# A change to a kernel

A Trainium2 kernel in Tile for eight cores. Each change is traced through the code before it is run; then its result is given, and at the end why.

## The reference

~~~python
import math
import jax, jax.numpy as jnp
from jax import lax
import numpy as np
D_MODEL = 1024
BATCH = 1
SEQ = 256
DEPTH = 2
N_EVEN = (DEPTH + 1) // 2
N_ODD = DEPTH // 2
D_FF = 2816
N_MOD = 9
EPS = 1e-6
ATT_HEADS = 4
ATT_QK_DIM = 64
ATT_V_DIM = 2 * ATT_QK_DIM
QK_COLS = ATT_HEADS * 2 * ATT_QK_DIM
ATT_WIDTH = ATT_HEADS * ATT_V_DIM
Q_BLOCK = 128
POOL_WINDOWS = (2, 4, 8, 16)
POOL_GROUPS = len(POOL_WINDOWS)
POOL_WIDTH = D_MODEL // 2
POOL_GROUP_DIM = POOL_WIDTH // POOL_GROUPS
AB_IN_WIDTH = 2 * QK_COLS + ATT_WIDTH + POOL_WIDTH
MIX_WIDTH = ATT_WIDTH + POOL_WIDTH
CONV_WIDTH = D_MODEL
CONV_K = 3
kernel_name = "hybrid_diffattn_pool_shortconv_macaron_adaln"
def rmsnorm(x, g):
    xf = x.astype(jnp.float32)
    y = xf * lax.rsqrt(jnp.mean(xf * xf, axis=-1, keepdims=True) + EPS)
    return (y * g.astype(jnp.float32)).astype(x.dtype)
def modulated_norm(x, g, shift, scale):
    return rmsnorm(x, g) * (1 + scale) + shift
def swiglu(h, wg, wu, wd):
    return (jax.nn.silu(h @ wg) * (h @ wu)) @ wd
def diff_attention(q1, q2, k1, k2, v, lam):
    b, h, s, _ = q1.shape
    nb = s // Q_BLOCK
    scale = ATT_QK_DIM ** -0.5
    kpos = jnp.arange(s)
    def blocks(q):
        return q.reshape(b, h, nb, Q_BLOCK, q.shape[-1]).transpose(2, 0, 1, 3, 4)
    def one_block(args):
        qa, qb, i = args
        qpos = i * Q_BLOCK + jnp.arange(Q_BLOCK)
        mask = kpos[None, :] <= qpos[:, None]
        def probs(q, k):
            sc = jnp.einsum('bhqd,bhkd->bhqk', q, k).astype(jnp.float32) * scale
            sc = jnp.where(mask, sc, -jnp.inf)
            return jax.nn.softmax(sc, axis=-1)
        w = probs(qa, k1) - lam * probs(qb, k2)
        return jnp.einsum('bhqk,bhkd->bhqd', w.astype(v.dtype), v)
    out = lax.map(one_block, (blocks(q1), blocks(q2), jnp.arange(nb)))
    return out.transpose(1, 2, 0, 3, 4).reshape(b, h, s, v.shape[-1])
def multiscale_pool(u, pool_w, pool_scale):
    b, s, _ = u.shape
    uf = u.astype(jnp.float32).reshape(b, s, POOL_GROUPS, POOL_GROUP_DIM)
    cs = jnp.cumsum(uf, axis=1)
    t = jnp.arange(s)
    outs = []
    for g, w in enumerate(POOL_WINDOWS):
        csg = cs[:, :, g]
        lagged = jnp.pad(csg, ((0, 0), (w, 0), (0, 0)))[:, :s]
        cnt = jnp.minimum(t + 1, w).astype(jnp.float32)[None, :, None]
        outs.append((csg - lagged) / cnt - uf[:, :, g])
    d = jnp.stack(outs, axis=2)
    y = jnp.einsum('bsgc,gcd->bsgd', d, pool_w.astype(jnp.float32))
    y = y.reshape(b, s, POOL_WIDTH) * pool_scale.astype(jnp.float32)
    return y.astype(u.dtype)
def attn_pool_mixer(h, layer_idx, w_in, qk_g, lq1, lk1, lq2, lk2, subln_g, pool_w, pool_scale, w_out):
    b, s, _ = h.shape
    proj = h @ w_in
    q, k, v, u = jnp.split(proj, [QK_COLS, 2 * QK_COLS, 2 * QK_COLS + ATT_WIDTH], axis=-1)
    q = rmsnorm(q.reshape(b, s, ATT_HEADS, 2, ATT_QK_DIM), qk_g[0]).transpose(0, 2, 3, 1, 4)
    k = rmsnorm(k.reshape(b, s, ATT_HEADS, 2, ATT_QK_DIM), qk_g[1]).transpose(0, 2, 3, 1, 4)
    v = v.reshape(b, s, ATT_HEADS, ATT_V_DIM).transpose(0, 2, 1, 3)
    lam_init = 0.8 - 0.6 * math.exp(-0.3 * layer_idx)
    f32 = jnp.float32
    lam = (jnp.exp(jnp.sum(lq1.astype(f32) * lk1.astype(f32)))
           - jnp.exp(jnp.sum(lq2.astype(f32) * lk2.astype(f32))) + lam_init)
    o = diff_attention(q[:, :, 0], q[:, :, 1], k[:, :, 0], k[:, :, 1], v, lam)
    o = rmsnorm(o, subln_g) * (1 - lam_init)
    o = o.transpose(0, 2, 1, 3).reshape(b, s, ATT_WIDTH)
    p = multiscale_pool(u, pool_w, pool_scale)
    return jnp.concatenate([o, p], axis=-1) @ w_out
def short_conv_mixer(h, w_in, conv_w, w_out):
    b_gate, c_gate, xin = jnp.split(h @ w_in, 3, axis=-1)
    v = c_gate * xin
    s = v.shape[1]
    vp = jnp.pad(v, ((0, 0), (CONV_K - 1, 0), (0, 0)))
    y = conv_w[0] * vp[:, 0:s]
    for j in range(1, CONV_K):
        y = y + conv_w[j] * vp[:, j:j + s]
    return (b_gate * y) @ w_out
def setup_float32(seed: int = 0) -> dict:
    key = jax.random.key(0)
    ks = jax.random.split(key, 24)
    f32 = jnp.float32
    def nrm(k, shape, scale):
        return jax.random.normal(k, shape, f32) * scale
    D = D_MODEL
    return {
        "x": nrm(ks[0], (BATCH, SEQ, D), 1.0),
        "c": nrm(ks[1], (BATCH, D), 1.0),
        "norm_g": 1.0 + nrm(ks[2], (DEPTH, 3, D), 0.05),
        "w_ada": nrm(ks[3], (DEPTH, D, N_MOD * D), D ** -0.5),
        "b_ada": nrm(ks[4], (DEPTH, N_MOD * D), 0.02),
        "ffn_wg": nrm(ks[5], (DEPTH, 2, D, D_FF), D ** -0.5),
        "ffn_wu": nrm(ks[6], (DEPTH, 2, D, D_FF), D ** -0.5),
        "ffn_wd": nrm(ks[7], (DEPTH, 2, D_FF, D), D_FF ** -0.5),
        "w_in_ab": nrm(ks[8], (N_EVEN, D, AB_IN_WIDTH), D ** -0.5),
        "qk_norm_g": 1.0 + nrm(ks[9], (N_EVEN, 2, ATT_QK_DIM), 0.05),
        "lambda_q1": nrm(ks[10], (N_EVEN, ATT_QK_DIM), 0.1),
        "lambda_k1": nrm(ks[11], (N_EVEN, ATT_QK_DIM), 0.1),
        "lambda_q2": nrm(ks[12], (N_EVEN, ATT_QK_DIM), 0.1),
        "lambda_k2": nrm(ks[13], (N_EVEN, ATT_QK_DIM), 0.1),
        "subln_g": 1.0 + nrm(ks[14], (N_EVEN, ATT_V_DIM), 0.05),
        "pool_w": nrm(ks[15], (N_EVEN, POOL_GROUPS, POOL_GROUP_DIM, POOL_GROUP_DIM), POOL_GROUP_DIM ** -0.5),
        "pool_scale": 1.0 + nrm(ks[16], (N_EVEN, POOL_WIDTH), 0.1),
        "w_out_ab": nrm(ks[17], (N_EVEN, MIX_WIDTH, D), MIX_WIDTH ** -0.5),
        "w_in_c": nrm(ks[18], (N_ODD, D, 3 * CONV_WIDTH), D ** -0.5),
        "conv_w": nrm(ks[19], (N_ODD, CONV_K, CONV_WIDTH), CONV_K ** -0.5),
        "w_out_c": nrm(ks[20], (N_ODD, CONV_WIDTH, D), CONV_WIDTH ** -0.5),
    }
def reference_float32(x, c, norm_g, w_ada, b_ada, ffn_wg, ffn_wu, ffn_wd, w_in_ab, qk_norm_g,
              lambda_q1, lambda_k1, lambda_q2, lambda_k2, subln_g, pool_w, pool_scale,
              w_out_ab, w_in_c, conv_w, w_out_c):
    b = x.shape[0]
    c_act = jax.nn.silu(c)
    for l in range(DEPTH):
        mod = (c_act @ w_ada[l] + b_ada[l]).reshape(b, N_MOD, 1, D_MODEL)
        sh1, sc1, g1, sh2, sc2, g2, sh3, sc3, g3 = [mod[:, i] for i in range(N_MOD)]
        h = modulated_norm(x, norm_g[l, 0], sh1, sc1)
        x = x + 0.5 * g1 * swiglu(h, ffn_wg[l, 0], ffn_wu[l, 0], ffn_wd[l, 0])
        h = modulated_norm(x, norm_g[l, 1], sh2, sc2)
        if l % 2 == 0:
            e = l // 2
            m = attn_pool_mixer(h, l, w_in_ab[e], qk_norm_g[e], lambda_q1[e], lambda_k1[e],
                                lambda_q2[e], lambda_k2[e], subln_g[e], pool_w[e],
                                pool_scale[e], w_out_ab[e])
        else:
            o = l // 2
            m = short_conv_mixer(h, w_in_c[o], conv_w[o], w_out_c[o])
        x = x + g2 * m
        h = modulated_norm(x, norm_g[l, 2], sh3, sc3)
        x = x + 0.5 * g3 * swiglu(h, ffn_wg[l, 1], ffn_wu[l, 1], ffn_wd[l, 1])
    return x
_drawn_inputs = setup_float32
def setup_float32(seed=0):
    import zlib
    import numpy as np
    out = dict(_drawn_inputs(seed))
    spreads = {}
    factors = {'qk_norm_g': 4.14, 'lambda_q1': 8.0, 'lambda_q2': 3.016, 'subln_g': 2.844}
    for name, (base, spread) in spreads.items():
        noise = np.random.default_rng([zlib.crc32(name.encode()), seed]).standard_normal(out[name].shape)
        drawn = base * np.exp(spread * noise) if base else spread * noise
        out[name] = __import__('jax').numpy.asarray(drawn.astype(out[name].dtype))
    for name, factor in factors.items():
        out[name] = (out[name] * factor).astype(out[name].dtype)
    return out
def setup_inputs():
    return {k: jnp.asarray(v).astype(jnp.bfloat16) for k, v in setup_float32(0).items()}
def reference(**inputs):
    out = reference_float32(**{k: v.astype(jnp.float32) for k, v in inputs.items()})
    return jax.tree.map(lambda v: v.astype(jnp.bfloat16), out)
~~~

## The kernel

This version passes the check below. Parts that the changes do not touch are left out, as marked.

~~~python
import math
import numpy as np
import ml_dtypes
import concourse.bass as bass
from concourse import mybir
BF = mybir.dt.bfloat16
F32 = mybir.dt.float32
ALU = mybir.AluOpType
AF = mybir.ActivationFunctionType
AX = mybir.AxisListType
GROUPS = [list(range(8))]
ALL = ("core_a", "core_b", "hbm")
EPS = 1e-6
LAM_INIT = 0.8 - 0.6 * math.exp(-0.3 * 0)
NEG = -1e30
ENG = mybir.EngineType
C_MASK, C_MSA, C_MSB, C_MPB, C_BLK, C_STK, C_END = 0, 256, 320, 384, 448, 576, 640
def _const_tables():
    tab = np.zeros((8, 128, C_END), np.float32)
    p = np.arange(128)[:, None]
    for pid in range(8):
# ... lines 22 to 25 left out
        tab[pid, :, C_MASK + 128:C_MASK + 256] = np.where(c <= tq, 0.0, NEG)
# ... lines 27 to 29 left out
        tab[pid, :, C_MSA:C_MSA + 64] = np.where(win, 1.0 / np.minimum(t + 1, w), 0.0) - (p == t)
        tab[pid, :, C_MSB:C_MSB + 64] = np.where(win, 1.0 / w, 0.0) - (p == t)
        tab[pid, :, C_MPB:C_MPB + 64] = np.where(p - 128 > t - w, 1.0 / w, 0.0)
        tab[pid, :, C_BLK:C_BLK + 128] = (p // 64) == (c // 64)
        tab[pid, :, C_STK:C_STK + 64] = (p % 64) == i
    return tab.astype(ml_dtypes.bfloat16), np.eye(128).astype(ml_dtypes.bfloat16)
# ... lines 36 to 48 left out
def kernel(tc, ins, outs):
# ... lines 50 to 52 left out
    j64 = (nc.vector.partition_id() % 2) * 64
# ... lines 54 to 56 left out
    with tc.sbuf_pool(name="wt", bufs=1) as W, tc.sbuf_pool(name="sb", bufs=2) as S, \
            tc.psum_pool(name="pu", bufs=3) as PU, tc.psum_pool(name="pd", bufs=1) as PD, \
            tc.psum_pool(name="pm", bufs=3) as PM, \
            tc.manual_schedule(engines={ENG.PE, ENG.DVE, ENG.Activation, ENG.Pool, ENG.SP}):
        V, A, T = nc.vector, nc.scalar, nc.tensor
        mm = T.matmul
# ... lines 63 to 81 left out
        def p_dn(l, f):
            for k in range(3):
                rows = 128 if k < 2 else 96
                piece(0.78, wd[l, f][0:rows, k, :], ins["ffn_wd"][l, f, k * 128:k * 128 + rows])
        def p_ada(l, i0, i1):
            for i in range(i0, i1):
                piece(0.78, wa[l][:, i * 1024:i * 1024 + 1024],
                      ins["w_ada"][l, bass.ds(pid * 128, 128), i * 1024:i * 1024 + 1024])
# ... lines 90 to 97 left out
        for ci in (1, 0, 2, 3):
            p_sq((wqk if ci < 2 else wvu)[:, :, ci % 2, :], wab[:, :, ci, bass.ds(h128, 128)])
# ... lines 100 to 110 left out
        for ci in (1, 2, 0):
            p_sq(wc[:, :, ci, :], wcv[:, :, ci, bass.ds(pid * 128, 128)])
# ... lines 113 to 116 left out
        def feed(depth):
            ds = []
            for i, (t, out, in_) in enumerate(pieces):
                d = ld(out=out, in_=in_)
                k = 4 if i < 10 else depth
                if len(ds) >= k:
                    tc.add_manual_dep(d.ins, ds[-k].ins.name, sync_dep, reason="load pacing")
                ds.append(d)
        ad = A.dma_start
# ... lines 126 to 138 left out
        pd(out=pr1[0:18, :], in_=ins["b_ada"].rearrange("l (i m p) -> (l i) (m p)", i=9, m=8)[:, bass.ds(gpid * 128, 128)])
        w0c = W.tile([128, 8, 2, 128], BF, name="w0c")
        w0v = ins["w_ada"][0].rearrange("(p t) (i m n) -> p t i (m n)", t=8, i=9, m=8)
        for i in range(2):
            ld(out=w0c[:, :, i, :], in_=w0v[:, :, i, bass.ds(pid * 128, 128)])
# ... lines 144 to 147 left out
        tab = W.tile([128, C_END], BF, name="tab")
        pieces.insert(4, (0.05, ccol[:], ins["c"].rearrange("o p -> p o")[bass.ds(pid * 128, 128), :]))
        pieces.insert(11, (0.4, tab[:], tab_d[bass.ds(pid, 1), :, :].rearrange("o p f -> (o p) f")))
# ... lines 151 to 157 left out
        feed(3)
        ident = idt[:]
        blk = tab[:, C_BLK:C_BLK + 128]
        wide = W.tile([128, 512], BF, name="wide")
        V.memset(wide[:], 1.0)
        ones = wide[:, 0:128]
        def warm(dst, n):
            d = dst.rearrange("p a b -> p (a b)") if len(dst.shape) == 3 else dst
            for _ in range(n):
                mm(d, ones, wide[:, 0:d.shape[1]], start=True, stop=True)
        negh = W.tile([128, 1], F32, name="negh")
# ... lines 169 to 174 stand in the diff
        V.memset(coef[:], 1.0)
        class Exchange:
            def __init__(self, stream, dsts):
                self.cm = tc.collective(replica_groups=GROUPS, shared_outs=dsts, sems=len(dsts), stream=stream)
                self.cc, self.i = self.cm.__enter__(), 0
            def send(self, dst, src, kind, pattern):
                r = self.cc.sems[self.i]
                self.i += 1
                inc = self.cc.remote_dma_broadcast_einops(dst, src, remote_sem=r, **{kind: pattern})
                self.cc.wait_inc(r, inc, acquire=[dst])
                if self.i == len(self.cc.sems):
# ... lines 186 to 194 left out
        spin = PU.tile([128, 512], F32, tag="u", name="spin")
        warm(spin[:], 8)
        cf = W.tile([128, 9], F32, name="cf")
        A.activation(cf[:, 0:8], c8[:], AF.Silu)
        chl = W.tile([128, 9, 2], BF, name="chl")
        split((chl[:, 0:8, 0], chl[:, 0:8, 1]), cf[:, 0:8])
        par = W.tile([128, 64], F32, name="par")
        identf = W.tile([128, 128], F32, name="identf")
        pt_ps = PM.tile([128, 32], BF, tag="m")
        x32 = W.tile([128, 2, 128], F32, name="x32")
        xps = [PM.tile([128, 128], BF, tag="m", name="xp") for hb in range(2)]
        for hb in range(2):
            T.transpose(xps[hb][:], xr[:, hb, :], ident)
            V.tensor_copy(x32[:, hb, :], xps[hb][:])
        V.tensor_copy(identf[:], ident)
        T.transpose(pt_ps[:], pr1[:], ident[0:32, 0:32])
        V.tensor_copy(par[:, 0:32], pt_ps[:])
        modv = [W.tile([128, 9], F32, name=f"modv{l}") for l in range(2)]
        avec, gvec, shv = {}, {}, {}
        def derive(l, i0, i1, tmp):
            def v0():
                V.tensor_tensor(modv[l][:, i0:i1], tmp, par[:, l * 9 + i0:l * 9 + i1], ALU.add)
            def v1():
                for s in range(3):
# ... lines 219 to 239 stand in the diff
            for i in range(n):
                for m in range(8):
                    col = (i0 + i) * 1024 + m * 128
                    mm(ps[:, m, i, :], wa[l][:, col:col + 128], chl[:, 8, :], start=True, stop=True)
            return ps
        def mods_pack(ps, dst, n):
            f = S.tile([128, 8, n], F32, tag=f"msum{n}", bufs=1, name="msum")
            V.tensor_reduce(f[:], ps[:], AX.X, ALU.add)
            V.tensor_copy(dst[:, :, 0:n], f[:])
            V.tensor_tensor(dst[:, :, n:2 * n], f[:], dst[:, :, 0:n], ALU.subtract)
        def mods_get(l, i0, i1, src):
            n = i1 - i0
            tmp = S.tile([128, n], F32, tag=f"mtmp{l}{i0}", bufs=1, name="mtmp")
            def v():
                V.tensor_reduce(tmp[:], src().rearrange("p s (z i) -> p i s z", z=2), AX.XY, ALU.add)
            return [v] + derive(l, i0, i1, tmp[:])
        ST = ("A", "B")
        class Half:
            pass
        nop = lambda: None
        hv = [Half(), Half()]
        for h_ in hv:
            h_.msg, h_.rn, h_.yq = None, [], []
        def open_ex(stream, what):
            dsts = []
            for w in what.split():
                if w[0] == "m":
                    dsts.append(mrcv[:])
                    continue
                h = hv["AB".index(w[1])]
                n = w[1]
                if w[0] == "r":
                    h.rn.append((S.tile([128, 8, 136], BF, tag="rcv" + n, name="rcv" + n), 128 + int(w[2:] or 0)))
                    dsts.append(h.rn[-1][0][:, :, 0:h.rn[-1][1]])
                elif w[0] == "y":
                    h.yq.append(S.tile([128, 8, 131], BF, tag="y" + n, name="y" + n))
                    dsts.append(h.yq[-1][:])
                else:
                    h.fin = S.tile([128, 8, 128], BF, tag="y" + n, name="fin" + n)
                    dsts.append(h.fin[:])
            ex[0] = Exchange(stream, dsts)
        def y_sq(hb):
            h = hv[hb]
            h.sq = S.tile([128, 128], BF, tag="sq", name="sq")
            A.activation(h.sq[:], x32[:, hb, :], AF.Square)
        def y_msg(hb, l, s):
            h = hv[hb]
            if h.msg is None:
                h.msg = S.tile([128, 131], BF, tag=f"ymsg{hb}", name="ymsg")
            V.tensor_scalar(h.msg[:, 0:128], x32[:, hb, :], avec[l, s][:], None, ALU.mult)
            V.tensor_copy(h.msg[:, 128:130], shv[l, s][:])
        def y_sum(hb):
            h = hv[hb]
            if h.msg is None:
                h.msg = S.tile([128, 131], BF, tag=f"ymsg{hb}", name="ymsg")
            sp = PM.tile([128, 1], F32, tag="m", name="sp")
            mm(sp[:], h.sq[:], ones[:, 0:1], start=True, stop=True)
            V.tensor_scalar(h.msg[:, 130:131], sp[:], 1.0 / 1024, EPS / 8, ALU.mult, ALU.add)
        def y_send(hb):
            h = hv[hb]
            h.yn = h.yq.pop(0)
            allgather(h.yn[:], h.msg[:])
            h.msg = None
        def norm(hb):
            h = hv[hb]
            h.y = h.yn
            ss = S.tile([128, 1], F32, tag="ss")
            V.tensor_reduce(ss[:], h.y[:, :, 130], AX.X, ALU.add)
            h.rc = S.tile([128, 1], F32, tag=f"rc{hb}")
            nc.gpsimd.tensor_tensor(h.rc[:], ss[:], negh[:], ALU.pow)
        def norm_bcast(hb):
            h = hv[hb]
            rp = PM.tile([128, 128], F32, tag="m")
            mm(rp[:], h.rc[:].broadcast_to([128, 128]), identf[:], start=True, stop=True)
            h.rb = S.tile([128, 128], F32, tag=f"rb{hb}")
            A.copy(h.rb[:], rp[:])
# ... lines 316 to 339 stand in the diff
                if hb == 0:
                    V.tensor_reduce(b[0:rows, mt, :], ps[0:rows, :, 128:130], AX.X, ALU.add)
                V.tensor_tensor(t[0:rows], ps[0:rows, :, 0:128], rb2(hb, rows, 2), ALU.mult)
# ... lines 343 to 350 stand in the diff
            h = hv[hb]
# ... lines 352 to 373 stand in the diff
            assert w_ == 128 + n
            alltoall(h.rcv[:, :, 0:128 + n], snd[:, :, 0:128 + n])
        def update(l, s, hb, ps):
            V.scalar_tensor_tensor(x32[:, hb, :], ps, gvec[l, s][:], x32[:, hb, :], ALU.mult, ALU.add)
        def reduce(hb):
            h = hv[hb]
# ... lines 380 to 452 stand in the diff
            return lnv
        def rs_exp(lnv, cols, tag):
            r = S.tile([128, cols], F32, tag=f"rs{tag}", name="rsv")
            A.activation(r[:], lnv[:], AF.Exp, scale=-0.5)
            return r
        def ab_qk(hb, ci, k0=0, k1=8):
            h = hv[hb]
            n = 130 if hb == 0 else 128
            if ci == 1 and k0 == 0:
                h.qk = PU.tile([128, 2, 132], F32, tag="u", name="qk")
                if hb == 0:
                    warm(h.qk[:], 2)
            for k in range(k0, k1):
                mm(h.qk[:, ci, 0:n], wqk[:, k, ci, :], h.y[:, k, 0:n], start=k == 0, stop=k == 7)
        def ab_vu(hb):
            h = hv[hb]
            h.vu = PU.tile([128, 256], F32, tag="u", name="vu")
            for k in range(8):
                mm(h.vu[:], h.y[:, k, 0:128], wvu[:, k].rearrange("p c n -> p (c n)"), start=k == 0, stop=k == 7)
        def ab_bias_mm():
            h = hv[0]
            h.bps = PM.tile([128, 2], F32, tag="m", name="bps")
            for k in range(8):
                mm(h.bps[:], wvu[:, k, 0, :], h.y[:, k, 128:130], start=k == 0, stop=k == 7)
        def ab_bias():
            V.tensor_reduce(bv[:], hv[0].bps[:], AX.X, ALU.add)
            V.tensor_tensor(bv[:], bv[:], lam1[:], ALU.mult)
        def ab_t(hb):
            h = hv[hb]
            if hb == 0:
                V.tensor_reduce(bqk[:], h.qk[:, :, 128:130], AX.X, ALU.add)
            t = h.qt = S.tile([128, 2, 128], F32, tag="qkt", name="qkt")
            V.tensor_tensor(t[:], h.qk[:, :, 0:128], rb2(hb, 128, 2), ALU.mult)
            h.sqk = S.tile([128, 192], BF, tag="sqk", name="sqk")
            h.tq = S.tile([128, 64], F32, tag="tq", name="tq")
# ... lines 488 to 498 stand in the diff
            V.scalar_tensor_tensor(kt[:, hb, :], h.qt[:, 1, :], bqk[:, 1:2], h.rq[:, 64:192], ALU.add, ALU.mult)
            V.scalar_tensor_tensor(h.qh[:], h.tq[:], gg[:], h.rq[:, 0:64], ALU.mult, ALU.mult)
# ... lines 501 to 510 stand in the diff
                mm(h.sc[rr, :], h.qh[rr, :], ktf[rr, 0:nk], start=True, stop=True)
        def ab_sm(hb):
            h = hv[hb]
# ... lines 514 to 520 stand in the diff
            A.activation(h.pe[:], sm[:], AF.Exp, bias=nmx[:], scale=-1.0, accum_out=h.den[:])
        def ab_cm(hb):
            h = hv[hb]
            rd = S.tile([128, 1], F32, tag="rd", name="rden")
# ... lines 525 to 543 stand in the diff
            mm(h.pp[:], wpool[:], h.ds[:], start=True, stop=True)
# ... lines 545 to 553 stand in the diff
            V.tensor_copy(h.wt[:, 0:hb + 1, :], wp[:, 0:hb + 1, :])
        def ab_op(hb):
            h = hv[hb]
            op = PM.tile([128, 64], F32, tag="m", name="op")
            for b in range(hb + 1):
                mm(op[:], vt[:, b, 0, :], h.wt[:, b, :], start=b == 0, stop=b == hb)
            h.so = S.tile([128, 64], BF, tag="so", name="so")
            A.activation(h.so[:], op[:], AF.Square, bias=bv[:])
            h.og = S.tile([128, 64], F32, tag="og", name="og")
            V.tensor_scalar(h.og[:], op[:], bv[:], gs[:], ALU.add, ALU.mult)
        def ab_sp2(hb):
            h = hv[hb]
            sp2 = PM.tile([128, 64], F32, tag="m", name="sp2")
            mm(sp2[:], ones, h.so[:], start=True, stop=True)
            h.lno = rs_ln(sp2[:], 128, 64, "o")
        def ab_omsg(hb):
            h = hv[hb]
            ro = rs_exp(h.lno, 64, "o")
            V.tensor_tensor(h.omsg[:, 0:64], h.og[:], ro[:], ALU.mult)
            h.rcv = h.rn.pop(0)[0]
            allgather(h.rcv[:, :, 0:128], h.omsg[:])
        def ab_out2(hb):
            h = hv[hb]
            h.ups = PM.tile([128, 512], F32, tag="m", name="rd")
            for k in range(8):
                part, hd = k // 4, k % 4
                mm(h.ups[:, 0:128], woab[:, k, :], h.rcv[:, 2 * hd:2 * hd + 2, part * 64:part * 64 + 64],
                   start=k == 0, stop=k == 7)
        bc = W.tile([128, 3], F32, name="bc")
        dcw = W.tile([128, 3, 128], BF, name="dcw")
        def c_params():
            for jj in range(3):
                V.tensor_scalar(dcw[:, jj, :], ident, par[:, 32 + jj:33 + jj], None, ALU.mult)
# ... lines 587 to 593 stand in the diff
                if gi == 0:
                    warm(ps[:], 2)
                h.cps.append(ps)
                for q, ci in enumerate(grp):
                    for k in range(8):
                        mm(ps[:, q, 0:n], wc[:, k, ci, :], h.y[:, k, 0:n], start=k == 0, stop=k == 7)
                if gi == 0:
                    norm_bcast(hb)
        def c_t(hb, gi):
            h = hv[hb]
            ps, g0, ng = ((h.cps[0], 1, 2), (h.cps[1], 0, 1))[gi]
            if gi == 0:
                h.ct = S.tile([128, 3, 128], F32, tag="ct", name="ct")
            if hb == 0:
                V.tensor_reduce(bc[:, g0:g0 + ng], ps[:, 0:ng, 128:130], AX.X, ALU.add)
            V.tensor_tensor(h.ct[:, g0:g0 + ng, :], ps[:, 0:ng, 0:128], rb2(hb, 128, ng), ALU.mult)
            if gi == 0:
                h.xi = S.tile([128, 128], F32, tag="cxi", name="cxi")
                A.activation(h.xi[:], h.ct[:, 2, :], AF.Identity, bias=bc[:, 2:3])
        def c_v(hb):
            h = hv[hb]
            o = 2 + hb * 128
            V.scalar_tensor_tensor(vbuf[:, o:o + 128], h.ct[:, 1, :], bc[:, 1:2], h.xi[:], ALU.add, ALU.mult)
        def c_conv(hb):
            h = hv[hb]
            h.cv = PM.tile([128, 128], F32, tag="m", name="cv")
            o = hb * 128
            for jj in range(3):
                mm(h.cv[:], dcw[:, jj, :], vbuf[:, o + jj:o + jj + 128], start=jj == 0, stop=jj == 2)
        def c_omsg(hb):
            h = hv[hb]
            h.omsg = S.tile([128, 128], BF, tag=f"omsg{hb}", name="omsg")
            V.scalar_tensor_tensor(h.omsg[:], h.ct[:, 0, :], bc[:, 0:1], h.cv[:], ALU.add, ALU.mult)
            h.rcv = h.rn.pop(0)[0]
            allgather(h.rcv[:, :, 0:128], h.omsg[:])
        def c_out(hb):
            h = hv[hb]
            h.ups = PM.tile([128, 512], F32, tag="m", name="rd")
# ... lines 632 to 645 stand in the diff
            def __init__(self, l, s, hb, mm_=reduce):
                nl, ns = (l, s + 1) if s < 2 else (l + 1, 0)
                self.red = lambda: mm_(hb)
                def upd():
                    update(l, s, hb, hv[hb].ups[:, 0:128])
                    y_sq(hb)
                self.upd = upd
                self.ym = lambda: y_msg(hb, nl, ns)
                self.ysum = lambda: y_sum(hb)
                self.ysend = lambda: y_send(hb)
            def all(self):
                return self.red, self.upd, self.ym, self.ysum, self.ysend
        def rget(l, i0, i1, hb):
            h = hv[hb]
            return mods_get(l, i0, i1, lambda: h.rcv[:, :, 128:128 + 2 * (i1 - i0)])
        mrcv = S.tile([128, 8, 8], BF, tag="mrcv", bufs=1)
# ... lines 662 to 667 stand in the diff
            y_sq(hb)
        for hb in range(2):
            y_sum(hb)
        for i in range(2):
# ... lines 672 to 678 stand in the diff
            v()
        for hb in range(2):
            y_msg(hb, 0, 0)
# ... lines 682 to 700 stand in the diff
        sB.red()
        sB.upd()
# ... lines 703 to 709 stand in the diff
        ab_pool2(0)
        ab_sm(0)
        ab_pool3(0)
        ab_pool4(0)
        ab_cm(0)
# ... lines 715 to 721 stand in the diff
        ab_sp2(0)
        ab_qk(1, 0, 4, 8)
        norm_bcast(1)
# ... lines 725 to 737 stand in the diff
        ab_pool3(1)
        sA.upd()
        sA.ym()
        sA.ysum()
        sA.ysend()
        ab_sm(1)
# ... lines 744 to 769 stand in the diff
        sB.ysend()
        c_omsg(0)
# ... lines 772 to 789 stand in the diff
~~~

## The check

Each version is built for the chip and then run in the instruction-level simulator with its race detector on. The run must end, and the outputs must be finite and agree with the reference within bounds. A version can fail by a data race, a semaphore race, a deadlock, NaN or inf, wrong values, a read of memory that it has not written, or a refusal by the build. The simulator fills memory that was never written with NaN and refuses most reads of bytes that still belong to an earlier tile. Tile gives a tile its slot at its first write; tiles of one tag take their slots in the order in which the code first writes them, while other ready work may be reordered; a deadlock over slots is found when the kernel is built.

## Change 1, to the kernel above

~~~diff
--- before.py
+++ after.py
@@ -169,6 +169,8 @@
         V.memset(negh[:], -0.5)
         epst = W.tile([128, 1], F32, name="epst")
         V.memset(epst[:], EPS)
+        early = W.tile([128, 64], BF, name="early")
+        V.tensor_copy(early[:], wide[:, bass.ds(j64, 64)])
         vbuf = W.tile([128, 258], BF, name="vbuf")
         V.memset(vbuf[:, 0:2], 0.0)
         coef = W.tile([128, 1], F32, name="coef")
@@ -219,21 +221,23 @@
                     if i0 <= 3 * s + 2 < i1:
                         g = gvec[l, s] = W.tile([128, 1], F32, name=f"g{l}{s}")
                         V.tensor_scalar(g[:], modv[l][:, 3 * s + 2:3 * s + 3], 1.0 if s == 1 else 0.5, None, ALU.mult)
+            def v15():
+                for s in range(3):
+                    if i0 <= 3 * s < i1:
+                        v = shv[l, s] = W.tile([128, 2], BF, name=f"sh{l}{s}")
+                        V.tensor_copy(v[:, 0:1], modv[l][:, 3 * s:3 * s + 1])
                 for s in range(3):
                     if i0 <= 3 * s + 1 < i1:
                         a = avec[l, s] = W.tile([128, 1], F32, name=f"a{l}{s}")
                         V.scalar_tensor_tensor(a[:], modv[l][:, 3 * s + 1:3 * s + 2], 1.0,
                                                par[:, 18 + l * 3 + s:19 + l * 3 + s], ALU.add, ALU.mult)
-                for s in range(3):
-                    if i0 <= 3 * s < i1:
-                        v = shv[l, s] = W.tile([128, 2], BF, name=f"sh{l}{s}")
-                        V.tensor_copy(v[:, 0:1], modv[l][:, 3 * s:3 * s + 1])
+                v2()
             def v2():
                 for s in range(3):
                     if i0 <= 3 * s < i1:
                         v = shv[l, s]
                         V.tensor_tensor(v[:, 1:2], modv[l][:, 3 * s:3 * s + 1], v[:, 0:1], ALU.subtract)
-            return [v0, v1, v2]
+            return [v0, v1, v15]
         def mods_mm(l, i0, i1):
             n = i1 - i0
             ps = PM.tile([128, 8, n, 2], F32, tag="m", name="mods")
@@ -316,24 +320,26 @@
         def rb2(hb, rows, n):
             return hv[hb].rb[0:rows].rearrange("p (o f) -> p o f", o=1).broadcast_to([rows, n, 128])
         bias_t = {(l, f): W.tile([128, 3, 2], F32, name=f"bu{l}{f}") for l in range(2) for f in range(2)}
-        def up_mm(l, f, hb, mt, gi):
+        def up_mm(l, f, hb, mt, gi, alone=False):
             h = hv[hb]
             n = 130 if hb == 0 else 128
             rows = 128 if mt < 2 else 96
             if gi == 0:
                 h.ps[mt] = PU.tile([128, 2, 132], F32, tag="u", name="ups")
-                if mt == 0:
-                    warm(h.ps[mt][:], 1)
+            elif alone:
+                h.ps[mt] = PM.tile([128, 2, 132], F32, tag="m", name="ups")
             w = (wg, wu)[gi][l, f]
             for k in range(8):
-                mm(h.ps[mt][0:rows, gi, 0:n], w[:, k, mt * 128:mt * 128 + rows], h.y[:, k, 0:n],
+                mm(h.ps[mt][0:rows, 0 if alone else gi, 0:n], w[:, k, mt * 128:mt * 128 + rows], h.y[:, k, 0:n],
                    start=k == 0, stop=k == 7)
         def up_t(l, f, hb, mt, gi=None):
             h = hv[hb]
             rows = 128 if mt < 2 else 96
-            b, ps = bias_t[l, f], h.ps[mt]
-            t = h.t[mt] = S.tile([128, 2, 128], BF, tag="t", bufs=3, name="t")
-            h.sg[mt] = S.tile([128, 128], BF, tag="sg", bufs=3, name="sg")
+            b = bias_t[l, f]
+            if gi != 1:
+                h.t[mt] = S.tile([128, 2, 128], BF, tag="t", bufs=3, name="t")
+                h.sg[mt] = S.tile([128, 128], BF, tag="sg", bufs=3, name="sg")
+            t, ps = h.t[mt], h.ps[mt]
             def silu():
                 A.activation(h.sg[mt][0:rows], t[0:rows, 0, :], AF.Silu, bias=b[0:rows, mt, 0:1])
             if gi is None:
@@ -343,8 +349,8 @@
                 silu()
             else:
                 if hb == 0:
-                    V.tensor_reduce(b[0:rows, mt, gi:gi + 1], ps[0:rows, gi, 128:130], AX.X, ALU.add)
-                V.tensor_tensor(t[0:rows, gi, :], ps[0:rows, gi, 0:128], h.rb[0:rows], ALU.mult)
+                    V.tensor_reduce(b[0:rows, mt, gi:gi + 1], ps[0:rows, 0, 128:130], AX.X, ALU.add)
+                V.tensor_tensor(t[0:rows, gi, :], ps[0:rows, 0, 0:128], h.rb[0:rows], ALU.mult)
                 if gi == 0:
                     silu()
         def up_act(l, f, hb, mt):
@@ -352,22 +358,30 @@
             rows = 128 if mt < 2 else 96
             V.scalar_tensor_tensor(h.act[0:rows, mt, :], h.t[mt][0:rows, 1, :], bias_t[l, f][0:rows, mt, 1:2],
                                    h.sg[mt][0:rows], ALU.add, ALU.mult)
-        def down(l, f, hb, mods=None):
+        def down(l, f, hb, mods=None, ysum=lambda: None, ysend=lambda: None, nxt=None):
             h = hv[hb]
             w = wd[l, f]
             n = 2 * (mods[2] - mods[1]) if mods else 0
             snd = S.tile([128, 8, 136], BF, tag=f"snd{hb}")
             dn = [PD.tile([128, 4, 128], F32, tag=f"d{q}", name=f"d{q}") for q in range(2)]
-            if mods:
-                mp = mods_mm(*mods)
             for ks in ((0, 1), (2,)):
                 for m in range(8):
                     for k in ks:
                         rows = 128 if k < 2 else 96
                         mm(dn[m // 4][:, m % 4, :], w[0:rows, k, m * 128:m * 128 + 128], h.act[0:rows, k, :],
                            start=k == 0 and m % 4 == 0, stop=k == 2, skip_group_check=True)
-            if mods:
-                mods_pack(mp, snd[:, :, 128:128 + n], n // 2)
+                    if k == 1 and m == 3:
+                        ysum()
+                        ysend()
+                if k == 1:
+                    if mods:
+                        mp = mods_mm(*mods)
+                    up_t(l, f, hb, 2, 1)
+                    up_act(l, f, hb, 2)
+                    if mods:
+                        mods_pack(mp, snd[:, :, 128:128 + n], n // 2)
+            if nxt is not None:
+                norm(nxt)
             A.copy(snd[:, 0:4, 0:128], dn[0][:])
             V.tensor_copy(snd[:, 4:8, 0:128], dn[1][:])
             h.rcv, w_ = h.rn.pop(0)
@@ -380,73 +394,78 @@
             h.ups = PM.tile([128, 512], F32, tag="m", name="rd")
             for r in range(8):
                 mm(h.ups[:, 0:128], ident, h.rcv[:, r, 0:128], start=r == 0, stop=r == 7)
-        def ffn_half(l, f, hb, red, upd, ym, ysum, ysend, opn, g_first=False, mods=None, get=(), hooks=()):
+        def ffn_half(l, f, hb, red, upd, ym, ysum, ysend, opn, g_first=False, mods=None, get=(), hooks=(), nxt=None):
             h = hv[hb]
             h.ps, h.t, h.sg = [None] * 3, [None] * 3, [None] * 3
             h.act = S.tile([128, 3, 128], BF, tag=f"act{hb}")
             hooks, get = list(hooks) + [nop] * 3, list(get) + [nop] * 5
-            norm(hb)
             if g_first:
+                norm(hb)
                 for mt in range(3):
                     up_mm(l, f, hb, mt, 0)
                 norm_bcast(hb)
                 for mt in range(3):
-                    up_mm(l, f, hb, mt, 1)
-                    up_t(l, f, hb, mt)
-                for mt in range(3):
-                    up_act(l, f, hb, mt)
-            else:
-                up_mm(l, f, hb, 0, 0)
-                hooks[0]()
-                up_mm(l, f, hb, 0, 1)
-                hooks[1]()
-                up_mm(l, f, hb, 1, 0)
-                hooks[2]()
-                norm_bcast(hb)
-                up_mm(l, f, hb, 1, 1)
-                get[0]()
-                up_t(l, f, hb, 0)
-                get[1]()
-                red()
-                up_t(l, f, hb, 1)
-                get[2]()
-                up_act(l, f, hb, 0)
-                get[3]()
-                upd()
+                    if mt == 2:
+                        up_t(l, f, hb, 2, 0)
+                    up_mm(l, f, hb, mt, 1, mt == 2)
+                    if mt < 2:
+                        up_t(l, f, hb, mt)
+                    if mt == 1:
+                        up_act(l, f, hb, 0)
                 up_act(l, f, hb, 1)
-                ym()
-                up_mm(l, f, hb, 2, 0)
-                up_mm(l, f, hb, 2, 1)
-                ysum()
-                ysend()
-                opn()
-                up_t(l, f, hb, 2)
-                up_act(l, f, hb, 2)
-            down(l, f, hb, mods)
+                down(l, f, hb, mods, nxt=nxt)
+                return
+            up_mm(l, f, hb, 0, 0)
+            hooks[0]()
+            up_mm(l, f, hb, 0, 1)
+            hooks[1]()
+            norm_bcast(hb)
+            up_t(l, f, hb, 0)
+            up_mm(l, f, hb, 1, 0)
+            hooks[2]()
+            up_mm(l, f, hb, 1, 1)
+            get[0]()
+            red()
+            up_t(l, f, hb, 1)
+            get[1]()
+            up_act(l, f, hb, 0)
+            get[2]()
+            upd()
+            up_act(l, f, hb, 1)
+            get[3]()
+            up_mm(l, f, hb, 2, 0)
+            ym()
+            up_t(l, f, hb, 2, 0)
+            up_mm(l, f, hb, 2, 1, True)
+            down(l, f, hb, mods, ysum, lambda: (ysend(), opn()), nxt)
         kt = W.tile([128, 2, 128], F32, name="kt")
         vt = W.tile([128, 2, 2, 128], BF, name="vt")
         bqk = W.tile([128, 2], F32, name="bqk")
         bv = W.tile([128, 1], F32, name="bv")
         lam1 = W.tile([128, 1], F32, name="lam1")
+        lps = W.tile([128, 2], F32, name="lps")
+        le = W.tile([128, 2], F32, name="le")
         gg = W.tile([128, 1], F32, name="gg")
         gs = W.tile([128, 1], F32, name="gs")
-        def mix_params():
+        def mix_params1():
             p2 = PM.tile([128, 32], BF, tag="m")
             T.transpose(p2[:], pr2[:], ident[0:32, 0:32])
             V.tensor_copy(par[:, 32:64], p2[:])
             pl = S.tile([128, 2], BF, tag="lam", bufs=1)
             lv = par[:, 39:43].rearrange("p (a b) -> p a b", b=2)
             V.tensor_tensor(pl[:], lv[:, :, 0], lv[:, :, 1], ALU.mult)
+            V.tensor_tensor(gg[:], par[:, 37:38], par[:, 38:39], ALU.mult)
+            V.tensor_scalar(gs[:], par[:, 36:37], 1.0 - LAM_INIT, None, ALU.mult)
             lp = PM.tile([128, 2], F32, tag="m")
             mm(lp[:], ones, pl[:], start=True, stop=True)
-            le = S.tile([128, 2], F32, tag="lame", bufs=1)
+            V.tensor_copy(lps[:], lp[:])
+        def mix_params2():
             A.preload_act_table_set("natural_log_exp_and_others")
-            A.activation(le[:], lp[:], AF.Exp)
+            A.activation(le[:], lps[:], AF.Exp)
+        def mix_params3():
             V.scalar_tensor_tensor(coef[64:128], le[64:128, 1:2], -LAM_INIT, le[64:128, 0:1], ALU.add, ALU.subtract)
             V.tensor_tensor(lam1[:], le[:, 1:2], le[:, 0:1], ALU.subtract)
-            V.tensor_tensor(gg[:], par[:, 37:38], par[:, 38:39], ALU.mult)
             V.tensor_scalar(lam1[:], lam1[:], 1.0 - LAM_INIT, None, ALU.add)
-            V.tensor_scalar(gs[:], par[:, 36:37], 1.0 - LAM_INIT, None, ALU.mult)
         def rs_ln(ss_ps, n, cols, tag):
             lnv = S.tile([128, cols], F32, tag=f"ln{tag}", name="lnv")
             A.activation(lnv[:], ss_ps, AF.Ln, scale=1.0 / n, bias=epst[:])
@@ -488,11 +507,11 @@
             A.activation(h.sqk[:, 64:192], t[:, 1, :], AF.Square, bias=bqk[:, 1:2])
             V.tensor_scalar(h.tq[:], t[:, 0, bass.ds(j64, 64)], bqk[:, 0:1], None, ALU.add)
             A.activation(h.sqk[:, 0:64], h.tq[:], AF.Square)
-        def ab_rs(hb):
-            h = hv[hb]
-            sp = PM.tile([128, 192], F32, tag="m", name="spq")
-            mm(sp[:], blk, h.sqk[:], start=True, stop=True)
-            h.rq = rs_exp(rs_ln(sp[:], 64, 192, "qk"), 192, "qk")
+        def ab_rs(hb, n):
+            h = hv[hb]
+            sp = fill("m", 192, n, "spq")
+            mm(sp, blk, h.sqk[:], start=True, stop=True)
+            h.rq = rs_exp(rs_ln(sp, 64, 192, "qk"), 192, "qk")
         def ab_qkn(hb):
             h = hv[hb]
             h.qh = S.tile([128, 64], F32, tag="qh", name="qh")
@@ -501,10 +520,10 @@
         def ab_v(hb):
             h = hv[hb]
             V.tensor_scalar(vt[:, hb].rearrange("p c n -> p (c n)"), h.vu[:], h.rc[:], None, ALU.mult)
-        def ab_sc(hb):
+        def ab_sc(hb, n=0):
             h = hv[hb]
             nk = (hb + 1) * 128
-            h.sc = PM.tile([128, nk], F32, tag="m", name="sc")
+            h.sc = fill("m", nk, n, "sc")
             ktf = kt[:].rearrange("p b n -> p (b n)")
             for s in range(2):
                 rr = slice(64 * s, 64 * s + 64)
@@ -514,7 +533,7 @@
             nk = (hb + 1) * 128
             sm = S.tile([128, nk], F32, tag=f"sm{hb}", name="sm")
             nmx = S.tile([128, 1], F32, tag="nmx", name="nmx")
-            V.tensor_tensor_reduce(sm[:], h.sc[:], tab[:, C_MASK + 256 - nk:C_MASK + 256], -0.125, 3e38,
+            V.tensor_tensor_reduce(sm[:], h.sc, tab[:, C_MASK + 256 - nk:C_MASK + 256], -0.125, 3e38,
                                    ALU.add, ALU.min, nmx[:])
             h.pe = S.tile([128, nk], F32, tag=f"pe{hb}", name="pe")
             h.den = S.tile([128, 1], F32, tag=f"den{hb}", name="den")
@@ -525,19 +544,19 @@
             V.reciprocal(rd[:], h.den[:])
             h.cm = S.tile([128, 64], F32, tag="cm", name="cm")
             V.tensor_scalar(h.cm[:], tab[:, C_STK:C_STK + 64], rd[:], coef[:], ALU.mult, ALU.mult)
-        def ab_pool1(hb):
+        def ab_pool1(hb, n=0):
             h = hv[hb]
             h.omsg = S.tile([128, 128], BF, tag=f"omsg{hb}", name="omsg")
-            h.dp = PM.tile([128, 64], F32, tag="m", name="dp")
+            h.dp = fill("m", 64, n, "dp")
             if hb == 0:
-                mm(h.dp[:], vt[:, 0, 1, :], tab[:, C_MSA:C_MSA + 64], start=True, stop=True)
+                mm(h.dp, vt[:, 0, 1, :], tab[:, C_MSA:C_MSA + 64], start=True, stop=True)
             else:
-                mm(h.dp[:], vt[:, 0, 1, :], tab[:, C_MPB:C_MPB + 64], start=True, stop=False)
-                mm(h.dp[:], vt[:, 1, 1, :], tab[:, C_MSB:C_MSB + 64], start=False, stop=True)
+                mm(h.dp, vt[:, 0, 1, :], tab[:, C_MPB:C_MPB + 64], start=True, stop=False)
+                mm(h.dp, vt[:, 1, 1, :], tab[:, C_MSB:C_MSB + 64], start=False, stop=True)
         def ab_pool2(hb):
             h = hv[hb]
             h.ds = S.tile([128, 64], BF, tag="ds", name="ds")
-            V.tensor_copy(h.ds[:], h.dp[:])
+            V.tensor_copy(h.ds[:], h.dp)
         def ab_pool3(hb):
             h = hv[hb]
             h.pp = PM.tile([128, 64], F32, tag="m", name="pp")
@@ -545,9 +564,9 @@
         def ab_pool4(hb):
             h = hv[hb]
             V.tensor_scalar(h.omsg[:, 64:128], h.pp[:], par[:, 35:36], None, ALU.mult)
-        def ab_wp(hb):
-            h = hv[hb]
-            wp = PM.tile([128, 2, 64], F32, tag="m", name="wp")
+        def ab_wp(hb, n):
+            h = hv[hb]
+            wp = fill("m", 128, n, "wp").rearrange("p (a b) -> p a b", b=64)
             for b in range(hb + 1):
                 mm(wp[:, b, :], h.pe[:, b * 128:b * 128 + 128], h.cm[:], start=True, stop=True)
             h.wt = S.tile([128, 2, 64], BF, tag="wt", name="wt")
@@ -587,7 +606,6 @@
         def c_proj(hb):
             h = hv[hb]
             n = 130 if hb == 0 else 128
-            norm(hb)
             h.cps = []
             for gi, grp in enumerate(((1, 2), (0,))):
                 ps = PU.tile([128, 2, 132], F32, tag="u", name="cps")
@@ -632,14 +650,14 @@
             for k in range(8):
                 mm(h.ups[:, 0:128], woc[:, k, :], h.rcv[:, k, 0:128], start=k == 0, stop=k == 7)
         dgl = W.tile([128, 128], BF, name="dgl")
-        def final(hb):
-            h = hv[hb]
-            ps = PM.tile([128, 128], F32, tag="m")
-            mm(ps[:], x32[:, hb, :], identf[:], start=True, stop=False)
+        def final(hb, n):
+            h = hv[hb]
+            ps = fill("m", 128, n, "fps")
+            mm(ps, x32[:, hb, :], identf[:], start=True, stop=False)
             for r in range(8):
-                mm(ps[:], h.rcv[:, r, 0:128], dgl[:], start=False, stop=r == 7)
+                mm(ps, h.rcv[:, r, 0:128], dgl[:], start=False, stop=r == 7)
             msg = S.tile([128, 128], BF, tag=f"omsg{hb}")
-            V.tensor_copy(msg[:], ps[:])
+            V.tensor_copy(msg[:], ps)
             allgather(h.fin[:], msg[:])
             ld(out=outs[0][0, hb * 128:hb * 128 + 128, :], in_=h.fin[:].rearrange("p r f -> p (r f)"))
         class steps:
@@ -662,6 +680,10 @@
         msnd = S.tile([128, 8, 8], BF, tag="msnd", bufs=1)
         def OE(stream, what):
             return lambda: open_ex(stream, what)
+        def fill(tag, cols, n, name):
+            t = PM.tile([128, 512], F32, tag=tag, name=name)
+            warm(t[:], n)
+            return t[:, 0:cols]
         open_ex("P", "yA yB")
         m0 = PU.tile([128, 2, 2], F32, tag="u")
         for hb in range(2):
@@ -672,7 +694,7 @@
             for t in range(8):
                 mm(m0[:, i, :], w0c[:, t, i, :], chl[:, t, :], start=t == 0, stop=t == 7)
             if i == 0:
-                warm(spin[:], 4)
+                warm(spin[:], 2)
         ms0 = S.tile([128, 2], F32, tag="ms0", bufs=1)
         V.tensor_reduce(ms0[:], m0[:], AX.X, ALU.add)
         for v in derive(0, 0, 2, ms0[:]):
@@ -682,19 +704,20 @@
             y_send(hb)
         A.activation(cf[:, 8:9], ccol[:], AF.Silu)
         split((chl[:, 8:9, 0], chl[:, 8:9, 1]), cf[:, 8:9])
-        warm(spin[:], 9)
+        mix_params1()
+        warm(spin[:], 8)
         open_ex("Q", "rA6 yA")
-        ffn_half(0, 0, 0, nop, nop, nop, nop, nop, nop, g_first=True, mods=(0, 2, 5))
-        ffn_half(0, 0, 1, *steps(0, 0, 0).all(), OE("P", "rB yB m rA yA"), get=rget(0, 2, 5, 0))
-        mix_params()
-        norm(0)
+        ffn_half(0, 0, 0, nop, nop, nop, nop, nop, nop, g_first=True, mods=(0, 2, 5), nxt=1)
+        ffn_half(0, 0, 1, *steps(0, 0, 0).all(), OE("P", "rB yB m rA yA"), get=rget(0, 2, 5, 0), nxt=0)
+        mix_params2()
         ab_qk(0, 1)
         ab_qk(0, 0)
         norm_bcast(0)
         ab_vu(0)
         ab_t(0)
         ab_bias_mm()
-        ab_rs(0)
+        mix_params3()
+        ab_rs(0, 2)
         ab_bias()
         ab_v(0)
         sB = steps(0, 0, 1)
@@ -703,7 +726,7 @@
         sB.ym()
         ab_qkn(0)
         ab_pool1(0)
-        ab_sc(0)
+        ab_sc(0, 2)
         sB.ysum()
         sB.ysend()
         mp = mods_mm(0, 5, 9)
@@ -715,7 +738,7 @@
         norm(1)
         mods_pack(mp, msnd[:], 4)
         alltoall(mrcv[:], msnd[:])
-        ab_wp(0)
+        ab_wp(0, 2)
         ab_qk(1, 1)
         ab_op(0)
         ab_qk(1, 0, 0, 4)
@@ -725,13 +748,13 @@
         ab_omsg(0)
         ab_vu(1)
         ab_t(1)
-        ab_rs(1)
+        ab_rs(1, 1)
         for v in mods_get(0, 5, 9, lambda: mrcv[:]):
             v()
         ab_qkn(1)
         ab_v(1)
         sA = steps(0, 1, 0, ab_out2)
-        ab_pool1(1)
+        ab_pool1(1, 3)
         sA.red()
         ab_sc(1)
         ab_pool2(1)
@@ -744,26 +767,27 @@
         open_ex("Q", "rB yB")
         ab_pool4(1)
         ab_cm(1)
-        ab_wp(1)
+        ab_wp(1, 3)
+        norm(0)
         def h0():
             ab_op(1)
         def h1():
             ab_sp2(1)
             ab_omsg(1)
             A.preload_act_table_set("silu_and_others")
-        ffn_half(0, 1, 0, *steps(0, 1, 1, ab_out2).all(), OE("P", "rA6 yA"), mods=(1, 0, 3), hooks=(h0, h1))
-        ffn_half(0, 1, 1, *steps(0, 2, 0).all(), OE("Q", "rB yB"), get=rget(1, 0, 3, 0))
+        ffn_half(0, 1, 0, *steps(0, 1, 1, ab_out2).all(), OE("P", "rA6 yA"), mods=(1, 0, 3), hooks=(h0, h1), nxt=1)
+        ffn_half(0, 1, 1, *steps(0, 2, 0).all(), OE("Q", "rB yB"), get=rget(1, 0, 3, 0), nxt=0)
+        ffn_half(1, 0, 0, *steps(0, 2, 1).all(), OE("P", "rA4 yA"), mods=(1, 3, 5), nxt=1)
+        ffn_half(1, 0, 1, *steps(1, 0, 0).all(), OE("Q", "rB8 yB rA yA"), mods=(1, 5, 9), get=rget(1, 3, 5, 0), nxt=0)
         c_params()
-        ffn_half(1, 0, 0, *steps(0, 2, 1).all(), OE("P", "rA4 yA"), mods=(1, 3, 5))
-        ffn_half(1, 0, 1, *steps(1, 0, 0).all(), OE("Q", "rB8 yB rA yA rB yB"), mods=(1, 5, 9), get=rget(1, 3, 5, 0))
         c_proj(0)
         sB = steps(1, 0, 1)
         gB = rget(1, 5, 9, 1)
         c_t(0, 0)
         sB.red()
+        sB.upd()
         c_t(0, 1)
         c_v(0)
-        sB.upd()
         sB.ym()
         c_conv(0)
         sB.ysum()
@@ -772,18 +796,21 @@
         for v in gB:
             v()
         V.tensor_scalar(dgl[:], ident, gvec[1, 2][:], None, ALU.mult)
+        norm(1)
         c_proj(1)
         sA = steps(1, 1, 0, c_out)
         c_t(1, 0)
         sA.red()
+        sA.upd()
         c_t(1, 1)
         c_v(1)
-        sA.upd()
         sA.ym()
         c_conv(1)
         sA.ysum()
         sA.ysend()
+        open_ex("P", "rB yB")
         c_omsg(1)
-        ffn_half(1, 1, 0, *steps(1, 1, 1, c_out).all(), OE("P", "rA fA rB fB"))
-        ffn_half(1, 1, 1, lambda: final(0), nop, nop, nop, nop, nop)
-        final(1)
+        norm(0)
+        ffn_half(1, 1, 0, *steps(1, 1, 1, c_out).all(), OE("Q", "rA fA rB fB"), nxt=1)
+        ffn_half(1, 1, 1, lambda: final(0, 0), nop, nop, nop, nop, nop)
+        final(1, 5)
~~~

### Trace

1. Hunks in order.
- `early`: a 128-byte W tile, copied on VectorE from `wide` at offset `j64`.
- `derive`: shift and scale move from `v1` into `v15`, which calls `v2`; the list is `[v0, v1, v15]`.
- `up_mm`/`up_t`: a warm goes away; an `alone` form puts the second product of mt=2 in a PM tile, tag `m`, index 0.
- `down`: takes `ysum`, `ysend`, `nxt`; `mods_mm`, the second part of `up_t` and `up_act` for mt=2 move between the two `ks` passes.
- `ffn_half`: new order; `norm` stays only in the `g_first` branch.
- `mix_params` is split in three, with `lps` and `le` in W.
- `ab_rs`, `ab_sc`, `ab_pool1`, `ab_wp`, `final`: PSUM comes from `fill` (tag `m`, [128,512]).
- `c_proj` loses `norm`. The driver changes warm counts, places `norm`, and splits the six-entry Q exchange into Q with four and P with two.

2. `V.tensor_copy(early[:], wide[:, bass.ds(j64, 64)])`: `V.memset(wide[:], 1.0)` stands earlier. `j64` is 0 or 64, so columns end at 128 of 512. `j64` comes from `nc.vector`, and the copy is on that engine. Nothing reads `early`, so its value cannot matter.

3. Does a consumer of `derive` run before its producer? For `rget(0,2,5,0)` the list is [reduce, v0, v1, v15]. `get[0]`, `get[1]`, `get[2]` come before `upd()`, so `gvec[0,0]` (index 2) exists when `update(0,0,0)` reads it. `get[3]` is v15 (indices 3 and 4, s=1) and stands before `ym()`, which reads `avec[0,1]` and `shv[0,1]`. In v15 column 0 of `v` is copied, then `v2()` writes column 1 from it, so `v[:, 0:2]` is whole. Pair (1,0,3) fills a and sh for `y_msg(hb,1,0)`; pair (1,3,5) fills `avec[1,1]`. `gB` runs before `sA.upd()` needs `gvec[1,1]`. `v2` is defined after `v15` but before any call. Closed.

4. The `alone` product. `up_t(..., 2, 0)` reads `h.ps[2]` while it still names the PU tile, index 0. Only then does `up_mm(..., 2, 1, True)` rebind it to the PM tile and write `0 if alone else gi`, which is index 0. In `down`, `up_t(..., 2, 1)` reads `ps[0:rows, 0, ...]`, the same index, rows 96. For hb=0, n=130 covers columns 128:130; for hb=1 they are not read. With gi=1 the old `h.t[2]` and `h.sg[2]` are kept, and gi=0 made them and ran `silu` with a bias that for hb=0 is written just before and that half 1 reuses. `up_act` for mt=2 follows both halves of `t` and `silu`, and writes `h.act[0:96, 2, :]` before the `(2,)` pass reads it.

5. Could removing `warm(h.ps[mt][:], 1)` expose unwritten PSUM? Reads are `ps[0:rows, :, 0:128]` plus 128:130 for hb=0, and the matmuls write exactly these. In the shared bank gi=1 opens with start after gi=0 has finished; the Trainium skill's PSUM page says `first_mm` clears bits, not data, so the finished gi=0 values stay.

6. `down` accumulation. `start=k == 0 and m % 4 == 0` is unchanged. The first pass ends with k==1; the insertion at m==3 writes `sp` in another tile, and `mods_mm` writes another PM tile. The second pass adds k=2 to each m. Neither insertion writes to a `dn` bank, so no bits of its open groups are cleared. The test after the m loop, `if k == 1`, holds for the first pass only. Closed.

7. PM has three slots. In an ordinary half the order is rp, rd, alone, sp, mods. rp is freed by `A.copy`, rd by `upd()`, both issued before alone. When mods is first written, alone and sp may be live, which leaves a slot. `mods_pack` and `up_t(…,2,1)` free theirs without a later matmul. In the g_first half there are rp, alone, mods. For the mixer, dp(0), sc(0), sp, mp: sp is released by `y_sum` before mp is needed, and dp and sc are read after. For half 1, dp, rd, sc are three, and `ab_pool2(1)` frees dp before pp. `fill` tiles are one bank each, as rd already is. PU: three `ps` tiles per half, earlier ones already read; spin and m0 see no access after ffn(0,0,0) begins its tiles. No cycle of slots shows.

8. `fill` with n > 0 writes all 512 columns with `wide[:, 0:512]`, and the real matmul then starts its own group. Does n=0 leave holes? sc(1) has two row halves written over all 256 columns, and `final(0, 0)` writes all 128. For wp each b has its own start, and the tensor_copy reads 0:hb+1 only. The returned value is already an AP, and every former `[:]` use is changed: `rs_ln(sp, ...)`, `h.sc`, `h.dp`, `ps`. `fill` is defined before its first call. Closed.

9. Does every `norm` see the right y? ffn(0,0,0) runs `norm(0)` itself, then nxt=1 after the initial `y_send(1)`. ffn(0,0,1) sends A in `down`, then `norm(0)` for `ab_qk(0, 1)`. The mixer keeps `norm(1)`. `norm(0)` after `ab_wp(1,3)` follows `sA.ysend()`. The remaining halves alternate nxt=1,1 and 0,0. c_proj(0) uses ffn(1,0,1)'s nxt=0; c_proj(1) has an explicit `norm(1)` after `sB.ysend()`. `norm(0)` precedes ffn(1,1,0), and its nxt=1 follows B's send. None is missing or doubled.

10. Exchange order. Q "rA6 yA": alltoall of A, then ysend A in the next `down`. Then `opn` opens P "rB yB m rA yA", and the same `down` pops rB. Later sends are yB, mrcv, rA, yA. Q "rB yB": omsg(1), ysend B. P "rA6 yA", Q "rB yB", P "rA4 yA", then Q "rB8 yB rA yA": alltoall with n=8, yB, omsg(0), yA. Q is then full, and P "rB yB" opens before `c_omsg(1)` pops rB; yB goes in ffn(1,1,0). Q "rA fA rB fB" matches down, final(0), down, final(1). The assert holds: 134, 134, 132, 136 and 128. Streams still alternate.

11. Are the receive slots, two per tag, free at each open? In ffn(1,0,1), the sixth yA takes the fourth's slot, last read in ffn(1,0,0); the fifth, just sent, sits in the other. The new P's yB takes the slot read in ffn(1,0,1), its rB the third rB's slot, read in ffn(1,0,0) by `red`. fB takes the c_proj(1) input's slot. All those readers were issued earlier. The Exchange body's closing lines are left out, but the sequence of calls it sees is consistent.

12. Could `norm(nxt)` before the `snd` copies block the cores in a ring? VectorE waits for y, which each core has sent earlier in its own program; no y waits for `snd` of that `down`. No cycle.

13. `mix_params1` writes `lps`, `gg`, `gs` and `par[:, 32:64]` well before use. `mix_params2` gives `le`, and `mix_params3` comes before `ab_bias` (lam1) and `ab_cm` (coef). `pr2`'s load is left out, and Tile orders it by the tile. Space growth is small.

14. No fault was found. The riskiest access is the read of the separate mt=2 tile at index 0, closed by `up_t(l, f, hb, 2, 0)` running before `h.ps[2]` is rebound; next comes the re-cut exchange, closed by step 10's send order. The forecast is a pass.

Verdict before the run: it passes the check (chance of passing: 86 in 100).

### Result

The version passed the check.

## Why change 1 passed

A near version gave wrong values:

~~~text
AssertionError: relative error 6.923018e-01 > 2e-2
assert 0.6923018407423421 < 0.02
~~~

From that version to this one:

~~~diff
--- before.py
+++ after.py
@@ -406,6 +406,9 @@
                 norm_bcast(hb)
                 for mt in range(3):
+                    if mt == 2:
+                        up_t(l, f, hb, 2, 0)
                     up_mm(l, f, hb, mt, 1, mt == 2)
-                    up_t(l, f, hb, mt, 0 if mt == 2 else None)
+                    if mt < 2:
+                        up_t(l, f, hb, mt)
                     if mt == 1:
                         up_act(l, f, hb, 0)
~~~

The place most easily broken is the rebinding of `h.ps[2]` in the `g_first` half. `up_mm(l, f, hb, 2, 0)` puts the gate product in a PU tile. `up_mm(..., 2, 1, True)` binds `h.ps[2]` to a PM tile and writes the up product at index 0. `up_t(..., gi=0)` reads `ps[0:rows, 0, 0:128]` through whichever tile the name holds at that moment.

In this version, `if mt == 2: up_t(l, f, hb, 2, 0)` stands before the rebinding, so the gate is read. `down` later calls `up_t(l, f, hb, 2, 1)` and reads the up product. The ordinary branch keeps the same order.

The near version calls `up_t(l, f, hb, mt, 0 if mt == 2 else None)` after `up_mm`, so it reads the up product as the gate too. The bias reduced for hb 0 at `b[0:rows, 2, 0:1]` is also the up bias, and half 1 reuses it. Every byte read was written and Tile orders the accesses, so the values are finite and wrong: relative error 6.923018e-01 against 2e-2. The rule comes from the code: a Python attribute resolves when the instruction is traced.

On a chip. No chip run of this version is shown, and a pass in the simulator leaves that open.

The trace in hindsight. The forecast was right. Step 4 decided it: it names the read of the old tile before the rebinding, the very order that the near version lacks, and step 14 ranks it riskiest. Step 9 is false in "alternate nxt=1,1 and 0,0": the remaining halves pass `nxt=1`, `nxt=0`, `nxt=1`, `nxt=0`, `nxt=1`, and the last `ffn_half` none. Its conclusion that no `norm` is missing or doubled holds on that recount. Step 11 rested on the left-out end of the Exchange body, and step 13 on the left-out load of `pr2`; the pass settles both for the simulator, as it does the slot argument of step 7.

To carry over. When a change splits one tile's two products over two tiles that share an attribute, check that each read is traced while the attribute still names the tile meant, particularly where both use the same index.
